# A change to a kernel

A Trainium2 kernel in raw Bass. Each change is traced through the code before it is run; then its result is given, and at the end why.

## The inputs

From the reference program:

~~~python
D_MODEL = 1024
BATCH = 1
SEQ = 128
DEPTH = 2
DEC_BATCH = 1
DEC_SEQ = 512
PAST_LEN = 128
GRID_W = 64
H_A = 4
D_A = 64
H_B = 4
D_B = 128
CONV_K = 5
CHUNK = 64
H_C = 4
D_C = 128
WIN_R = 8
WIN_C = 16
N_EXPERTS = 16
D_EXPERT = 1024
EC_FACTOR = 2
Q_BLOCK = 128
ROPE_BASE = 10000.0
EPS = 1e-6
NEG = -1e30
W_A = H_A * 2 * D_A
W_B = H_B * D_B
W_C = H_C * D_C
SPLIT_SIZES = (W_A, W_A, W_A,
               W_B, W_B, W_B, W_B,
               2 * H_B, 2 * H_B,
               W_C, W_C, W_C,
               D_MODEL, D_MODEL, D_MODEL)
D_IN = 3 * W_A + 4 * W_B + 4 * H_B + 3 * W_C + 3 * D_MODEL
kernel_name = 'hybrid_diffusion_prefix_trunk_step'
_drawn_inputs = setup_inputs
def setup_inputs(seed: int = 0) -> dict:
    key = jax.random.key(seed)
    keys = iter(jax.random.split(key, 40))
    def nrm(shape, scale):
        return jax.random.normal(next(keys), shape, jnp.float32) * scale
    D = D_MODEL
    dt = jnp.exp(jax.random.uniform(next(keys), (DEPTH, 2, H_B), jnp.float32, math.log(1e-3), math.log(1e-1)))
    return {
        'x_prompt': nrm((BATCH, SEQ, D), 1.0),
        'x_sample': nrm((DEC_BATCH, DEC_SEQ, D), 1.0),
        'c': nrm((DEC_BATCH, D), 1.0),
        'cache_diff_k': nrm((DEC_BATCH, DEPTH, PAST_LEN, H_A, 2 * D_A), 1.0),
        'cache_diff_v': nrm((DEC_BATCH, DEPTH, PAST_LEN, H_A, 2 * D_A), 1.0),
        'cache_na_k': nrm((DEC_BATCH, DEPTH, PAST_LEN, H_C, D_C), 1.0),
        'cache_na_v': nrm((DEC_BATCH, DEPTH, PAST_LEN, H_C, D_C), 1.0),
        'state_delta': nrm((DEC_BATCH, DEPTH, 2, H_B, D_B, D_B), 0.1),
        'c_ctx': nrm((D,), 1.0),
        'w_ada': nrm((DEPTH, D, 6 * D), 0.5 * D ** -0.5),
        'b_ada': nrm((DEPTH, 6 * D), 0.02),
        'g_norm1': 1.0 + nrm((DEPTH, D), 0.02),
        'g_norm2': 1.0 + nrm((DEPTH, D), 0.02),
        'w_in': nrm((DEPTH, D, D_IN), D ** -0.5),
        'conv_w': nrm((DEPTH, CONV_K, 3 * W_B), CONV_K ** -0.5),
        'a_log': jnp.log(jax.random.uniform(next(keys), (DEPTH, 2, H_B), jnp.float32, 1.0, 16.0)),
        'dt_bias': jnp.log(jnp.expm1(dt)),
        'g_onorm': 1.0 + nrm((DEPTH, D_B), 0.02),
        'lam_qk': nrm((DEPTH, 4, D_A), 0.1),
        'g_subln': 1.0 + nrm((DEPTH, 2 * D_A), 0.02),
        'rpb': nrm((DEPTH, H_C, 2 * WIN_R - 1, 2 * WIN_C - 1), 0.1),
        'w_br_a': nrm((DEPTH, W_A, D), W_A ** -0.5),
        'w_br_b': nrm((DEPTH, W_B, D), W_B ** -0.5),
        'w_br_c': nrm((DEPTH, W_C, D), W_C ** -0.5),
        'w_out': nrm((DEPTH, D, D), D ** -0.5),
        'w_router': nrm((DEPTH, D, N_EXPERTS), D ** -0.5),
        'w_e_gate': nrm((DEPTH, N_EXPERTS, D, D_EXPERT), D ** -0.5),
        'w_e_up': nrm((DEPTH, N_EXPERTS, D, D_EXPERT), D ** -0.5),
        'w_e_down': nrm((DEPTH, N_EXPERTS, D_EXPERT, D), D_EXPERT ** -0.5),
        'g_final': 1.0 + nrm((D,), 0.02),
    }
def setup_inputs(seed=0):
    import zlib
    import numpy as np
    out = dict(_drawn_inputs(seed))
    spreads = {}
    factors = {'cache_na_k': 3.719,
     'cache_na_v': 3.182,
     'state_delta': 3.342,
     'g_norm2': 6.615,
     'g_onorm': 8.0,
     'g_subln': 8.0,
     'rpb': 64.0,
     'g_final': 8.555}
    for name, (base, spread) in spreads.items():
        noise = np.random.default_rng([zlib.crc32(name.encode()), seed]).standard_normal(out[name].shape)
        drawn = base * np.exp(spread * noise) if base else spread * noise
        out[name] = __import__('jax').numpy.asarray(drawn.astype(out[name].dtype))
    for name, factor in factors.items():
        out[name] = (out[name] * factor).astype(out[name].dtype)
    return out
~~~

## The kernel

This version passes the check below. Parts that the changes do not touch are left out, as marked.

~~~python
import math
from contextlib import ExitStack
import numpy as np
import concourse.bass as bass
from concourse import mybir
F32 = mybir.dt.float32
U32 = mybir.dt.uint32
ALU = mybir.AluOpType
ACT = mybir.ActivationFunctionType
AX = mybir.AxisListType.X
P = 128
D = 1024
KD = D // P
# ... lines 14 to 37 left out
RING = 3
# ... lines 39 to 43 left out
UNITS_OF = dict(ada=0, fm=5, tm=5, br=5, late=0)
# ... lines 45 to 48 left out
for _s in [("va", 0), ("kc", 0), ("qc", 0), ("vc", 0), ("qa", 0), ("ka", 0)] + [("g" + b, i) for b in "ab" for i in (0, 1)]:
    if _a < 12:
        FILL += [("ada", _a), _s] + [("fold", _a)] * (_a % 4 == 3)
# ... lines 52 to 54 left out
SPILLED = [_f for _f in FILL if _f[0] not in ("ada", "fold")]
PLAN = [("ada", a) for a in range(4)] + [("qb", 0), ("kb", 0), ("vb", 0), ("zb", 0)]
PLAN += [_f for _f in FILL if _f[0] != "fold"] + LATE
PLAN += [("br" + b, i) for b in BRANCHES for i in (0, 1)] + [("wo", 0), ("wo", 1)]
def kind_of(name):
    return "ada" if name == "ada" else "late" if name == "gc" else "tm" if name in ("va", "vc") else "br" if name.startswith("br") else "fm"
CHUNK_AT, UNIT_AT = {}, {}
_u = 0
for _c, (_n, _i) in enumerate(PLAN):
    CHUNK_AT[_n, _i], UNIT_AT[_n, _i] = _c, _u
    _u += UNITS_OF[kind_of(_n)]
# ... lines 66 to 77 left out
MOE_DONE = {_m: _q + 1 + sum(_part == "d1" for _, _part in MOE[:_q + 1]) for _q, _m in enumerate(MOE)}
# ... lines 79 to 89 left out
def slot_of(c):
    l, q = c // LAYER_CHUNKS, c % LAYER_CHUNKS
    if q < PRE_CHUNKS:
        return q % RING, l * (PRE_CHUNKS // RING + NMOE // MRING) + q // RING + 1
    s, n = (q - PRE_CHUNKS) % MRING, (q - PRE_CHUNKS) // MRING + 1
    if s == RING:
        return s, l * (NMOE // MRING) + n
    return s, (l + 1) * (PRE_CHUNKS // RING) + l * (NMOE // MRING) + n
# ... lines 98 to 112 left out
def chunk_no(l, name, i=0):
    return l * LAYER_CHUNKS + CHUNK_AT[name, i]
def chunk_used(c):
    l, q = c // LAYER_CHUNKS, c % LAYER_CHUNKS
    if q < PRE_CHUNKS:
        name, i = PLAN[q]
        if name == "ada":
            return "ada_computed", ada_no(l, i) + 1
        if kind_of(name) == "late":
# ... lines 122 to 124 left out
        return "unit_computed", unit_no(l, name, i) + UNITS_OF[kind_of(name)]
# ... lines 126 to 133 left out
def constants():
# ... lines 135 to 145 left out
    for qt in (0, 1, NTS - 1):
# ... lines 147 to 149 left out
        masks.append(np.where((w >= cs) & (w < cs + WIN_C), 0.0, NEG))
# ... lines 151 to 156 left out
    ang = (pos[p // 32, :] * inv[p % quarter][:, None]).astype(np.float32)
    sign = np.where((p // quarter) % 2 == 0, -1.0, 1.0)[:, None]
    put("cos", np.cos(ang))
    put("sin", np.sin(ang) * sign)
    put("eps", np.full((P, 1), EPS))
# ... lines 162 to 181 stand in the diff
    unit = next(at)
    left = unit[3]
    for gap, n in GAPS.items():
        out[gap] = []
        for _ in range(n):
# ... lines 187 to 189 left out
            if left == 0:
                out[gap].append(unit[:3])
                unit = next(at, None)
# ... lines 193 to 201 left out
    out, at = {}, 0
# ... lines 203 to 242 left out
class Chain:
    def __init__(self, eng, sem):
        self.eng, self.sem, self.n = eng, sem, 0
    def mark(self, ins):
        ins.then_inc(self.sem, 1)
# ... lines 248 to 253 stand in the diff
def build(nc, A, O):
    with ExitStack() as ctx:
        sig = Signals(nc, ctx)
        def sb(name, words):
            return ctx.enter_context(nc.sbuf_tensor(name, [P, words], F32))
        xT = sb("xT", KD * T)[:, :].rearrange("p (k t) -> p k t", k=KD)
        hT = sb("hT", KD * T)[:, :].rearrange("p (k t) -> p k t", k=KD)
        ring = sb("ring", RING * 4096)[:, :].rearrange("p (s w) -> p s w", s=RING)
        ring = [ring[:, s, :] for s in range(RING)]
# ... lines 263 to 266 left out
        ccol = sb("ccol", 8 * KD + 6)
# ... lines 268 to 281 left out
        def at(off, shape):
            n = int(np.prod(shape))
            v = arena[:, off:off + n]
            if len(shape) == 2:
                v = v.rearrange("p (a b) -> p a b", a=shape[0])
            if len(shape) == 3:
                v = v.rearrange("p (a b c) -> p a b c", a=shape[0], b=shape[1])
            return v
# ... lines 290 to 305 left out
        lrow = [arena[:, 19968 + 1280 * i:21248 + 1280 * i] for i in range(2)]
        xl = arena[:, 22528:23808]
        GB, gL, gE = [[at(23808 + 1024 * a + 512 * i, (H, P)) for i in range(2)] for a in range(3)]
        XB, gN, gAT = GB[0:2], gL[0:2], gE[0:2]
        for a, bufs in enumerate((GB, gL, gE)):
            bufs += [at(19968 + 1024 * a + 512 * i, (H, P)) for i in range(2)]
# ... lines 312 to 317 stand in the diff
        ctok = [at(15360 + 1024 * i, (H, P)) for i in range(2)]
        cval = [at(15872 + 1024 * i, (H, P)) for i in range(2)]
        ckT = at(17408, (H, P))
        prob = [at(17920 + 1280 * i, (2, T)) for i in range(2)]
        comb = [at(20480 + 512 * i, (TS,)) for i in range(2)]
        combx = [at(21504 + 512 * i, (NTS, P)) for i in range(2)]
# ... lines 324 to 340 left out
        ring.append(at(15872, (4096,)))
# ... lines 342 to 358 left out
        W = [work[:, 512 * i:512 * i + 512] for i in range(6)]
# ... lines 360 to 410 left out
        def _(sp):
            def slot_free(c):
                if c == PRE_CHUNKS + RING or c == LAYER_CHUNKS + PRE_CHUNKS + RING:
                    sp.wait_ge(sig["rows_moved"], 16 * (MOVES * (c // LAYER_CHUNKS) + NT + 1))
                elif c >= RING:
                    name, value = chunk_used(slot_before(c))
                    sp.wait_ge(sig[name], value)
            def load(c, src, words=4096, n=512):
                slot_free(c)
                s = slot_of(c)[0]
                sp.dma_start(ring[s][:, 0:words].rearrange("p (k n) -> p k n", n=n), src)\
                    .then_inc(sig[f"chunk{s}_loaded"], 16)
            for l in range(DEPTH):
                def load_plan(q):
                    name, i = PLAN[q]
                    c = chunk_no(l, name, i)
                    if name == "ada":
# ... lines 428 to 430 left out
                    elif name == "wo":
                        load(c, A["w_out"][l].rearrange("(k p) n -> p k n", p=P)[:, :, 512 * i:512 * i + 512])
                    elif name.startswith("br"):
# ... lines 434 to 437 left out
                def store_plan(q):
# ... lines 439 to 442 left out
                    for j in range(5):
                        n = stage_no(name, i, j)
                        if n in ROTATED_AT:
                            continue
                        sp.wait_ge(sig["unit_emptied"], unit_no(l, name, i, j) + 1)
                        if kind_of(name) == "tm":
                            dst = to[:, 512 * j:512 * j + 512]
                        elif j:
# ... lines 451 to 494 left out
                sp.wait_ge(sig["mod_ready"], 6 * (l + 1))
# ... lines 496 to 525 left out
                for g in range(2, 6):
# ... lines 527 to 530 left out
                    back(flat(gsig[g]), "g" + BRANCHES[g // 2], g % 2, f"gate{g % 2}_loaded")
# ... lines 532 to 544 left out
        def _(pool):
# ... lines 546 to 548 left out
            for l in range(DEPTH):
# ... lines 550 to 572 left out
                def load_sums(m):
                    d, t = PAIRS[m]
                    pool.dma_start(GB[m % NBUF].rearrange("p h c -> p (h c)"),
                                   gscr[l, H * P * (NT * d + t):H * P * (NT * d + t + 1)].partition_broadcast(P))\
                        .then_inc(sig[f"sums{m % NBUF}_loaded"], 16)
# ... lines 578 to 612 left out
                for p in range(NG // 2):
                    for r, (name, j) in enumerate(ROTATED):
                        if ROTATED_IN[r] != p:
                            continue
# ... lines 617 to 626 left out
                for i, (kk, vv) in enumerate((("cache_diff_k", "cache_diff_v"), ("cache_na_k", "cache_na_v"))):
                    if i:
                        pool.wait_ge(sig["state_stored"], 32 * (l + 1))
                    pool.dma_start(ctok[i], A[kk][0, l]).then_inc(sig[f"cache{i}_loaded"], 16)
                    pool.dma_start(cval[i], A[vv][0, l]).then_inc(sig[f"cache{i}_loaded"], 16)
                pool.wait_ge(sig["scratch_moved"], 48 * (l + 1))
                def load_bias(h):
# ... lines 634 to 638 left out
                    for r in range(GROWS):
                        off = ((l * H + h) * (2 * WIN_R - 1) + WIN_R - 1 - r) * row + COLS - 1
                        pool.dma_start(bmt[h % 2][COLS * r:COLS * r + COLS, 0, :].rearrange("p (r x) -> p r x", r=GROWS),
                                       bass.AP(scr.tensor, off, [[RPW - 1, COLS], [row, GROWS], [1, WINK]]))\
                            .then_inc(sig[f"bias{h % 2}_loaded"], 16)
                def mask_bias(h):
                    b = bmt[h % 2]
                    raw = b[:, 0, :].rearrange("p (b a x) -> p a b x", b=NTS, a=2)
                    pool.wait_ge(sig[f"bias{h % 2}_loaded"], 16 * GROWS * (l * H // 2 + h // 2 + 1))
# ... lines 648 to 651 left out
                    for kind in range(3):
                        for half in range(2):
# ... lines 654 to 656 left out
                            if kind == 2 * half:
                                for s in range(2):
                                    x = slice(COLS // 2 * (1 - s), COLS // 2 * (2 - s))
                                    pool.tensor_tensor(out[:, 64 * s:64 * s + 64].rearrange("p (a b c) -> p a b c", a=2, b=NTS),
                                                       rel[:, :, :, x], mask[:, x].unsqueeze(1).unsqueeze(1)
                                                       .to_broadcast([P, 2, NTS, COLS // 2]),
                                                       ALU.add).then_inc(sig["bias_ready"], 1)
                            else:
                                pool.tensor_tensor(out.rearrange("p (a b c) -> p a b c", a=2, b=NTS), rel,
                                                   mask.unsqueeze(1).unsqueeze(1).to_broadcast([P, 2, NTS, COLS]), ALU.add)\
# ... lines 667 to 678 left out
                for half in range(2):
# ... lines 680 to 683 left out
                    pool.tensor_tensor(x, x, xtmpp[:, half], ALU.add).then_inc(sig["prompt_added"], 1)
# ... lines 685 to 687 left out
                for e in range(NE + 1):
                    if e < NE:
                        if e >= NROWS:
                            pool.wait_ge(sig["rows_turned"], l * NE + e - NROWS + 1)
                        pool.indirect_dma_start(picked[e % NROWS][0:SL, :], None, h2rows[l],
                                                bass.IndirectOffsetOnAxis(token[:, e:e + 1], 0))\
                            .then_inc(sig[f"rows{e % NROWS}_loaded"], 16)
# ... lines 695 to 697 left out
                    if e >= 2:
# ... lines 699 to 705 left out
                        pool.indirect_dma_start(moesum[l], bass.IndirectOffsetOnAxis(token[:, s:s + 1], 0),
                                                Y[s % NROWS][0:SL, :], None, compute_op=ALU.add)\
# ... lines 708 to 712 left out
        def _(pe):
# ... lines 714 to 720 left out
            def chunk_in(c):
                s, n = slot_of(c)
                pe.wait_ge(sig[f"chunk{s}_loaded"], 16 * n)
                return ring[s].rearrange("p (k n) -> p k n", n=512)
            def used(ins):
                ins.then_inc(sig["unit_computed"], 1)
            def project(l, name, i, src, kk=KD, wait=None, after=None):
                c = chunk_no(l, name, i)
                w = chunk_in(c)
                bank = begin(unit_no(l, name, i))
                for m in range(4):
                    for k in range(kk):
                        if wait and m == 0:
                            pe.wait_ge(*wait(k))
# ... lines 735 to 739 left out
                for m in range(4):
                    bank = begin(unit_no(l, name, i, 1 + m))
                    for k in range(kk):
                        if wait and m == 0:
                            pe.wait_ge(*wait(KD + k))
# ... lines 745 to 749 left out
            def ada(l, a):
                w = chunk_in(chunk_no(l, "ada", a))
                j, big = a % 4, W[1 if l and a < 4 else 5]
                if a >= 4 and j == 0:
                    pe.wait_ge(sig["mod_ready"], 6 * l + a // 2)
                for r in range(2):
                    for q in range(4):
                        at0 = 8 * (2 * q + r) + 6 - 2 * j
                        last = mm(big[32 * q:32 * q + 8, :], ccol[:, at0:at0 + 8], w[:, 2 * q + r, :],
                                  start=j == 0 and r == 0, stop=j == 3 and r == 1)
# ... lines 760 to 765 stand in the diff
                    last = mm(W[5][:, 8 * m:8 * m + 8], adarow[a >= 4][:, tile_t(m)], C("fold")[:, 0:8], start=True, stop=True)
                last.then_inc(sig["ada_computed"], 1)
                yield
            def modulate(l, a):
                for _ in ada(l, a):
                    pass
            def fill_rows(l, name, i):
                w = chunk_in(chunk_no(l, name, i))
                bank = begin(unit_no(l, name, i))
                for m in range(4):
                    for k in range(KD):
                        last = mm(bank[:, tile_t(m)], w[:, k, m * P:(m + 1) * P], hT[:, k, TS:T],
                                  start=k == 0, stop=k == KD - 1)
                        if m == 3 and k == KD - 1:
                            used(last)
                        if k % 4 == 3:
                            yield
                for m in range(4):
                    bank = begin(unit_no(l, name, i, 1 + m))
                    for k in range(KD):
                        last = mm(bank[:, :], w[:, k, m * P:(m + 1) * P], hT[:, k, 0:TS],
                                  start=k == 0, stop=k == KD - 1)
                        if k == KD - 1:
                            used(last)
                        yield
            def fill_tokens(l, name, i):
                w = chunk_in(chunk_no(l, name, i))
                for t in range(NT):
                    big = begin(unit_no(l, name, i, t))
                    for k in range(KD):
                        last = mm(big[:, :], hT[:, k, tile_t(t)], w[:, k, :], start=k == 0, stop=k == KD - 1)
                        if k == KD - 1:
                            used(last)
                        yield
            def late_units(l, i):
                for j in range(5):
                    n = 5 * (2 * l + i) + j
                    w = chunk_in(chunk_no(l, *LATE[i]))
                    if n:
                        pe.wait_ge(sig["late_emptied"], n)
                    for s in range(KD):
# ... lines 807 to 814 left out
                        if s == KD - 1:
                            last.then_inc(sig["late_computed"], 1)
                        yield
            def rows_of_16(banks, at0, k, start, stop):
                q = k % 4
                w = small[:, at0 + 16 * k:at0 + 16 * k + 32]
# ... lines 821 to 835 stand in the diff
                mm(W[1][:, 0:TP], ones[:, :], sqsum[:, TS:T], start=True, stop=False)
                pe.wait_ge(sig["squared"], KD * (n + 1))
                mm(W[0][:, :], ones[:, :], sqb[:, 1, 0:TS], start=False, stop=True)
                mm(W[1][:, 0:TP], ones[:, :], sqb[:, 1, TS:T], start=False, stop=True)\
                    .then_inc(sig["square_summed"], 1)
# ... lines 841 to 852 left out
            for l in range(DEPTH):
                if l == 0:
                    modulate(0, 3)
                    for _ in fold(0, 3):
# ... lines 857 to 885 left out
                for i, s in enumerate(("qb", "kb", "vb", "zb")):
# ... lines 887 to 891 left out
                    project(l, s, 0, hT, wait=(lambda k: (sig["h_ready"], 2 * l * KD + k + 1)) if i == 0 else None,
                            after=beside_gate if s == "zb" else None)
                fills = filler(l)
                def fill(gap):
                    for _ in range(GAPS[gap]):
                        next(fills, None)
# ... lines 898 to 971 left out
                for _ in fills:
                    pass
                for br in range(2):
# ... lines 975 to 979 left out
                    pe.wait_ge(sig[f"cache{br}_loaded"], 32 * (l + 1))
# ... lines 981 to 990 left out
                    def scores(i):
# ... lines 992 to 1001 left out
                        elif br:
                            q = aQ[:, h, tile_t(qt)]
                            mm(s[0][:, 2 * P:3 * P], q, ckT[:, h, :], start=True, stop=True)
                            for u in range(2):
                                for at_, k in columns(aK[:, h, 0:TS], (qt + u - 1) % NTS):
                                    last = mm(s[0][:, P * u + at_.start:P * u + at_.stop], q, k, start=True, stop=True)
# ... lines 1008 to 1057 left out
                    for i in range(NA):
                        if i == 0:
                            for _ in range(KD):
                                next(extra)
# ... lines 1062 to 1065 left out
                        if i and AUNITS[i][1] in (1, 2):
                            if AUNITS[i][1] == 1:
                                pe.wait_ge(sig["attn_out"], NPV * nb + AUNITS[i][0] + 1)
                            for _ in range(KD // 2):
                                next(extra)
# ... lines 1071 to 1087 left out
                for u in range(KD):
                    half, m = u // 4, u % 4
                    if m == 0:
                        wo.append(chunk_in(chunk_no(l, "wo", half)))
# ... lines 1092 to 1180 left out
                def turn_rows(e):
                    b = e % NROWS
                    pe.wait_ge(sig[f"rows{b}_loaded"], 16 * (l * len(range(b, NE, NROWS)) + e // NROWS + 1))
# ... lines 1184 to 1187 left out
                def expert_chunk(e, part):
                    n = moe_no(l, e, part)
                    w = chunk_in(l * LAYER_CHUNKS + PRE_CHUNKS + MOE_AT[e, part])\
# ... lines 1191 to 1193 left out
                    if half == 0 and l * NE + e:
                        if kind == "g":
                            pe.wait_ge(sig["hid_gated"], l * NE + e)
                        elif kind == "u":
# ... lines 1198 to 1288 left out
        def _(act):
# ... lines 1290 to 1292 left out
            for half in range(2):
                act.dma_start(xT[:, 4 * half:4 * half + 4, :], A["x"][:, 4 * half:4 * half + 4, :])\
                    .then_inc(sig[f"x{half}_loaded"], 16)
# ... lines 1296 to 1298 left out
            def emptied(ins):
                ins.then_inc(sig["unit_emptied"], 1)
# ... lines 1301 to 1304 left out
            def ada(l, a):
                act.wait_ge(sig["ada_computed"], ada_no(l, a) + 1)
                if a % 4 == 3:
                    a_(adarow[a >= 4], W[1 if l and a < 4 else 5][:, :], ACT.Copy).then_inc(sig["mod_ready"], 1)
            def fold(l, a):
                act.wait_ge(sig["ada_computed"], ada_no(l, a) + 2)
                a_(mod[:, 4 * a - 12:4 * a + 4, :].rearrange("p (j m) g -> p j m g", m=4),
                   W[5][:, 0:32].rearrange("p (m j g) -> p j m g", m=4, j=4), ACT.Copy).then_inc(sig["mod_ready"], 1)
# ... lines 1313 to 1340 left out
            for k in range(KD):
                if k % 4 == 0:
                    act.wait_ge(sig[f"x{k // 4}_loaded"], 16)
# ... lines 1344 to 1347 left out
            for l in range(DEPTH):
# ... lines 1349 to 1390 left out
                def keep_keys(t):
# ... lines 1392 to 1395 left out
                    ch.wait()
# ... lines 1397 to 1430 left out
                def square_out(i):
                    t = GROUPS[i][1]
                    act.wait_ge(sig["o_added"], NG * l + i + 1)
                    for h in range(H):
                        n = H * (NT * l + [g[1] for g, add in zip(GROUPS, ADDS) if add].index(t)) + h
# ... lines 1436 to 1465 left out
                for br in range(2):
# ... lines 1467 to 1475 left out
                    def exps(i):
# ... lines 1477 to 1489 left out
                        elif br == 0:
# ... lines 1491 to 1510 left out
                    def copy_out(h):
# ... lines 1512 to 1515 left out
                        elif br:
# ... lines 1517 to 1549 left out
                for b, s in enumerate(BRANCHES):
                    for half in range(2):
# ... lines 1552 to 1555 left out
                        act.wait_ge(sig[f"gate{half}_loaded"], 16 * (3 * l + b + 1))
# ... lines 1557 to 1576 left out
                def route(i, tiles, cols, bank, sums):
# ... lines 1578 to 1580 left out
                    a_(rstd[:, tiles], sums[:, 0:tiles.stop - tiles.start], ACT.Sqrt, bias=eps, scale=1.0 / D)\
# ... lines 1582 to 1658 left out
        def _(dve):
            v_ = nc.vector
            ch = Chain(dve, sig["vec_chain"])
            TT, TSC, STT = v_.tensor_tensor, v_.tensor_scalar, v_.scalar_tensor_tensor
# ... lines 1663 to 1670 left out
            def add_square(n, k, words=T):
                if 1 <= k < KD - 1:
# ... lines 1673 to 1676 left out
                    TT(total, total if k > 1 else sqb[:, 0, 0:words], sqb[:, k % 2, 0:words], ALU.add)\
                        .then_inc(sig["square_added"], 1)
            def norm_scale(g, col):
                cols = GRP[g][1]
                for k in range(KD):
                    STT(hT[:, k, cols], xT[:, k, cols], col(k, g), rt[:, 0, cols], ALU.mult, ALU.mult)\
# ... lines 1683 to 1690 left out
            v_.memset(ccol[:, :], 0.0).then_inc(sig["cond_cleared"], 1)
            dve.wait_ge(sig["consts_loaded"], 16)
            for l in range(DEPTH):
# ... lines 1694 to 1701 left out
                dve.wait_ge(sig["mod_ready"], 6 * l + 2)
                ch.link(TT(mod[:, 0:16, :], mod[:, 0:16, :],
                           vcol[:, 0:16].unsqueeze(2).to_broadcast([P, 16, 2]), ALU.add))
                ch.link(STT(amod[:, 0], mod[:, 8:16, :], 1.0, vcol[:, V_G1:V_G1 + 8].unsqueeze(2).to_broadcast([P, KD, 2]),
                            ALU.add, ALU.mult))
# ... lines 1707 to 1712 left out
                for a, b in ((0, 2), (TS + 2, TS + 6), (T + 6, T + 8)):
                    ch.mark(v_.memset(pre[:, :, a:b], 0.0))
                for s in range(2):
                    ins = v_.memset(state[2 + s], 0.0)
                    if s:
                        ins.then_inc(sig["state_zeroed"], 1)
                ch.wait()
                for i, s in enumerate(("qb", "kb", "vb")):
                    for h in range(H):
# ... lines 1722 to 1728 left out
                        for j in range(1, CONV):
                            last = STT(dst, src[:, j:j + T + 4], taps[j], dst, ALU.mult, ALU.add)
# ... lines 1731 to 1737 left out
                ch.mark(v_.tensor_copy(by_tile(beta), ab[:, :, 8:16].rearrange("p t (d h) -> p t d h", d=2)))
                ch.link(TT(by_tile(gt1), ab[:, :, 0:8].rearrange("p t (d h) -> p t d h", d=2),
                           dtb.unsqueeze(1).to_broadcast([P, NT, 8]).rearrange("p t (d h) -> p t d h", d=2), ALU.add))
                STT(gt2, gt1, -1.0, gt1, ALU.mult, ALU.max).then_inc(sig["dt_abs"], 1)
                dve.wait_ge(sig["rates_ready"], 2 * l + 2)
                ch.mark(TSC(beta, beta, 1.0, None, ALU.add))
                ch.link(STT(gt1, gt1, 0.0, gt2, ALU.max, ALU.add))
                for d in range(2):
                    g, x = [y[:, 20 * d:20 * d + 20].rearrange("p (t h) -> p t h", t=NT) for y in (gg, gt1)]
                    last = STT(g, x, -1.0, nega[:, 4 * d:4 * d + 4].unsqueeze(1).to_broadcast([P, NT, H]), ALU.mult, ALU.mult)
                last.then_inc(sig["g_ready"], 1)
                ch.mark(v_.reciprocal(beta, beta))
# ... lines 1750 to 1760 left out
                ch.mark(TSC(ssq, ssq, EPS, P * EPS, ALU.add, ALU.mult))
                ch.link(TSC(ssk, ssk, EPS, None, ALU.add))
# ... lines 1763 to 1765 left out
                def differences(m):
                    d, t = PAIRS[m]
                    n, p = 2 * NT * l + m, m % NBUF
                    dve.wait_ge(sig[f"sums{p}_loaded"], 16 * (pairs_on(p) * l + m // NBUF + 1))
# ... lines 1770 to 1772 left out
                    STT(gL[p], heads(C("tri")[:, (1 - d) * P:(2 - d) * P]), FAR, gE[p], ALU.mult, ALU.add)\
                        .then_inc(sig["gdiff_ready"], 1)
                    STT(gE[p], heads(C("strict")[:, d * P:(d + 1) * P]), -FAR, gE[p], ALU.mult, ALU.add)\
                        .then_inc(sig["gdiff_ready"], 1)
                def lower(m):
# ... lines 1778 to 1781 left out
                    ch.mark(TT(gL[p], gL[p], h4(W[2 * (t % 2)]), ALU.mult))
                    TT(gE[p], gE[p], h4(W[2 * (t % 2) + 1]), ALU.mult).then_inc(sig["lower_ready"], 1)
                    ch.wait()
# ... lines 1785 to 1802 left out
                for j in range(NB - 1, 0, -1):
                    row = lrow[j % 2][:, 0:NM * j].rearrange("p (m c) -> p m c", c=j)
                    prod = xl[:, 0:NM * j].rearrange("p (m c) -> p m c", c=j)
                    ch.mark(TT(prod, row, Xc[:, :, j:j + 1].to_broadcast([P, NM, j]), ALU.mult))
                    if j > 1:
                        ch.mark(spread_row(j - 1))
                    ch.wait()
# ... lines 1810 to 1821 left out
                ch.mark(TT(bk1.rearrange("p (d c) -> p d c", d=2), beta.rearrange("p (d c) -> p d c", d=2), both(rk), ALU.mult))
                ch.link(TT(bexp, bk2, eg, ALU.mult))
                dve.wait_ge(sig["vtok_ready"], NT * (l + 1))
                def rotate(hook):
                    for (name, j), part in ROTATIONS[hook]:
# ... lines 1827 to 1830 left out
                            if n:
                                dve.wait_ge(sig["rotated"], n)
                            ch.link(v_.stream_shuffle(rot, x, [(i + 16) % 32 for i in range(32)]))
                        elif part == 1:
                            ch.mark(TT(rot, rot, C("sin"), ALU.mult))
                        elif part == 2:
# ... lines 1837 to 1847 stand in the diff
                        TT(gVB[a], gVB[a], gKB[a], ALU.subtract).then_inc(sig["v_ready"], 1)
                    for a, (d, t, st) in enumerate(two):
                        dve.wait_ge(sig["s_computed"], 6 * n + a + 3)
# ... lines 1851 to 1856 stand in the diff
                        last = v_.tensor_copy(gV[a], h4(W[a]))
# ... lines 1858 to 1863 stand in the diff
                        for a in range(2):
                            r = block_rows(a, s)
# ... lines 1866 to 1871 stand in the diff
                        spread_inverse(2 * p + 3)
                    rotate((p, 5))
                    dve.wait_ge(sig["av_computed"], 2 * n + 1)
                    for a, (d, t, st) in enumerate(two):
                        for h in range(H):
                            last = STT(st[:, h, :], st[:, h, :], of(egl, d, t)[:, h:h + 1], W[a][:, tile_t(h)], ALU.mult, ALU.add)
                        last.then_inc(sig["state_updated"], 1)
                    dve.wait_ge(sig["av_computed"], 2 * n + 2)
                    ch.wait()
                    for a, (d, t, st) in enumerate(two):
                        ch.link(TT(gO[a], gO[a], h4(W[2 + a]), ALU.add))
                        ot = otok[:, t, :].rearrange("p (h c) -> p h c", h=H)
                        if ADDS[2 * p + a]:
                            dve.wait_ge(sig["o_added"], 2 * n + a)
                            TT(ot, ot, gO[a], ALU.add).then_inc(sig["o_added"], 1)
# ... lines 1887 to 1891 left out
                STT(orms, orms, 1.0 / P, ssq, ALU.mult, ALU.add).then_inc(sig["token_sums"], 1)
# ... lines 1893 to 1898 left out
                for h in range(H):
# ... lines 1900 to 1902 left out
                    STT(obT[:, h, 0:TS], W[b][:, :], gcol, obT[:, h, 0:TS], ALU.mult, ALU.mult)
                    STT(obT[:, h, TS:T], W[b + 1][:, 0:TP], gcol, obT[:, h, TS:T], ALU.mult, ALU.mult)\
# ... lines 1905 to 1907 left out
                v_.tensor_reduce(lam4[:, 0:2], lq.rearrange("p (a b c) -> p a b c", a=2, b=2)[:, :, 0, :], AX, ALU.add)\
                    .then_inc(sig["lam_dots"], 1)
                for br in range(2):
                    nb = 2 * l + br
                    if br:
                        dve.wait_ge(sig["mod_ready"], 6 * (l + 1))
                        ch.link(TT(mod[:, 16:48, :], mod[:, 16:48, :],
                                   vcol[:, 16:48].unsqueeze(2).to_broadcast([P, 32, 2]), ALU.add))
                        STT(amod[:, 1], mod[:, 32:40, :], 1.0, vcol[:, V_G2:V_G2 + 8].unsqueeze(2).to_broadcast([P, KD, 2]),
                            ALU.add, ALU.mult).then_inc(sig["mod2_ready"], 1)
                    if br == 0:
                        dve.wait_ge(sig["lam_exp"], l + 1)
                        ch.link(TT(lamc, lam4[:, 3:4], lam4[:, 2:3], ALU.subtract))
                        ch.link(TSC(lamc, lamc, -lam0, None, ALU.add))
                    def maxima(i):
# ... lines 1923 to 1926 left out
                        if h < 0:
                            m = mxp.rearrange("p (g c) -> p g c", c=2)
                            if br == 0:
                                ch.mark(v_.tensor_reduce(m[:, :, 1], h4(s[2]), AX, ALU.max))
# ... lines 1931 to 1934 left out
                        elif br == 0:
# ... lines 1936 to 1938 left out
                        else:
# ... lines 1940 to 1943 left out
                            ch.mark(STT(near[:, 0:2 * P], s[0][:, 0:2 * P], P ** -0.5, bmt[h % 2][:, TAIL[qt], :],
                                        ALU.mult, ALU.add))
# ... lines 1946 to 1948 left out
                    def combine(i):
# ... lines 1950 to 1956 left out
                        if h < 0:
# ... lines 1958 to 1962 left out
                            if br == 0:
                                ch.link(TSC(cfg[:, :, 1], cfg[:, :, 1], lamc, None, ALU.mult))
                                ch.mark(TT(cm, pc[1], cols4(cfg[:, :, 1]), ALU.mult))
                                ch.link(TT(pc[0], pc[0], cols4(cfg[:, :, 0]), ALU.mult))
                                TT(cm, pc[0], cm, ALU.add).then_inc(sig["probs_ready"], 1)
# ... lines 1968 to 1971 left out
                        if br == 0:
                            ch.link(v_.reciprocal(cf[p], rs[p][:, 0:2]))
                            ch.link(TSC(prob[p][:, 1, :], prob[p][:, 1, :], cf[p][:, 1:2], lamc, ALU.mult, ALU.mult))
                            ch.mark(STT(x, prob[p][:, 0, CTX[0]], cf[p][:, 0:1], prob[p][:, 1, CTX[1]], ALU.mult, ALU.add))
                            STT(comb[p], prob[p][:, 0, MAIN[0]], cf[p][:, 0:1], prob[p][:, 1, MAIN[1]], ALU.mult, ALU.add)\
                                .then_inc(sig["probs_ready"], 1)
                        else:
                            ch.link(v_.reciprocal(cf[p][:, 0:1], rs[p][:, 0:1]))
                            ch.mark(TSC(x, prob[p][:, 0, 2 * P:3 * P], cf[p][:, 0:1], None, ALU.mult))
# ... lines 1981 to 1988 left out
                    ch.wait()
                def scale_sub(h):
# ... lines 1991 to 1994 left out
                    STT(oaT[:, h, :], oaT[:, h, :], vcol[:, V_GS:V_GS + 1], rt1[:, h, :], ALU.mult, ALU.mult)\
                        .then_inc(sig["sub_scaled"], 1)
                dve.wait_ge(sig["late_stored"], 160 * (l + 1))
                for b in range(3):
                    for half in range(2):
                        def merge(dst, gate, prod):
                            if b == 0:
                                TT(dst, gate, prod, ALU.mult).then_inc(sig["merged_ready"], 1)
                            else:
                                ch.link(TT(prod, gate, prod, ALU.mult))
                                TT(dst, dst, prod, ALU.add).then_inc(sig["merged_ready"], 1)
# ... lines 2006 to 2015 left out
                ch.mark(v_.memset(wr2[:, 2 * KD * NE:], 0.0))
                for g in range(2):
                    ch.mark(TT(wsh[:, :, g, :], wrt, mod[:, 24:32, g].unsqueeze(2).to_broadcast([P, KD, NE]), ALU.mult))
                ch.wait()
                v_.tensor_reduce(wsum, wsh.rearrange("p k g e -> p g e k"), AX, ALU.add)
# ... lines 2021 to 2024 left out
                ch.mark(v_.memset(best[0:NE, SL:SL + 16], 0.0))
                ch.link(v_.memset(slot[0:NE, SL:SL + 16], 0.0))
                dve.wait_ge(sig["x_moved"], 16 * (2 * l + 2))
                for u in range(KD):
                    dve.wait_ge(sig["unit_emptied"], wo_unit(l, u // 4, u % 4) + 1)
                    x = xT[:, u, 0:TS]
                    TT(x, x, xtmp[:, u % 2, :], ALU.add).then_inc(sig["x_added"], 1)
                    add_square(2 * l + 1, u, TS)
                def route(i, tiles):
# ... lines 2034 to 2043 left out
                    ch.link(TT(lg, lg, added, ALU.add))
                    ch.link(v_.tensor_reduce(sof[:, tiles], lg, AX, ALU.max))
                    TT(lg, lg, spread(sof), ALU.subtract).then_inc(sig["logits_shifted"], 1)
                def shares(i, tiles):
# ... lines 2048 to 2050 left out
                    ch.link(v_.tensor_reduce(sof[:, tiles], aff[:, tiles, :], AX, ALU.add))
# ... lines 2052 to 2074 left out
                TSC(slot[0:NE, SLS:SL], rank[:, SLS:SL], float(TS), None, ALU.add).then_inc(sig["slots_ready"], 1)
# ... lines 2076 to 2089 left out
                def modulate_rows(e):
# ... lines 2091 to 2093 left out
                    for b in range(2):
                        turned = W[b][:, 0:4 * (SLS + SLOTP)].rearrange("p (k s) -> p k s", k=4)
                        for g, cols in groups:
                            scale = amod[:, 1, 4 * b:4 * b + 4, g].unsqueeze(2).to_broadcast([P, 4, cols.stop - cols.start])
                            ch.mark(TT(x[:, 4 * b:4 * b + 4, cols], turned[:, :, cols], scale, ALU.mult))
                    ch.wait()
                    for g, cols in groups:
                        add = mod[:, 24:32, g].unsqueeze(2).to_broadcast([P, KD, cols.stop - cols.start])
                        last = TT(x[:, :, cols], x[:, :, cols], add, ALU.add)
                    last.then_inc(sig["xe_ready"], 1)
                def copy_rows(e):
# ... lines 2105 to 2110 left out
                    for c in range(4):
                        r = slice(SLOTP * c, SLOTP * c + SLOTP)
                        STT(y[SLS:SLS + SLOTP, 256 * c:256 * c + 256], W[5][r, 0:256], gpro[r, e:e + 1], gatep[r, :],
                            ALU.mult, ALU.mult)
                    dve.wait_ge(sig["moe_computed"], moe_no(l, e, "d1") + 1)
                    for half in range(2):
                        r = slice(SLS * half, SLS * half + SLS)
                        STT(y[0:SLS, 512 * half:512 * half + 512], W[2][r, :], gsam[r, e:e + 1], gates[r, :],
# ... lines 2119 to 2142 left out
            def finish(t):
                dve.wait_ge(sig["tokens_rooted"], 2 * DEPTH + t + 1)
                ch.link(v_.reciprocal(orms[:, t:t + 1], orms[:, t:t + 1]))
                STT(ysum[t], ysum[t], orms[:, t:t + 1], frow, ALU.mult, ALU.mult).then_inc(sig["y_ready"], 1)
            dve.wait_ge(sig["vectors_loaded"], 16 * DEPTH + 16)
            dve.wait_ge(sig["scattered"], 16 * SUMS * DEPTH)
            for t in range(NT):
                for half, bank in enumerate(last_banks(t)):
                    dve.wait_ge(sig["sum_turned"], (KD + 2) * (DEPTH - 1) + 2 * t + half + 1)
                    x = ysum[t][:, 512 * half:512 * half + 512]
                    last = TT(x, bank[:, :], x, ALU.add)
# ... lines 2154 to 2179 left out
def kernel(**inputs):
    import concourse.bacc as bacc
    from concourse.bass_utils import run_bass_kernel_spmd
# ... lines 2183 to 2192 left out
    return tuple(r.results[0][f"out_{name}"] for name, _ in _OUTS)
~~~

## The check

Each version is built for the chip and then run in the instruction-level simulator with its race detector on. The run must end, and the outputs must be finite and agree with the reference within bounds. A version can fail by a data race, a semaphore race, a deadlock, NaN or inf, wrong values, a read of memory that it has not written, or a refusal by the build. The simulator fills memory that was never written with NaN and refuses most reads of bytes that still belong to an earlier tile. The race detector takes semaphore waits and drains, with what follows from them, as order. Queue order serves between TensorE's matmuls and transposes, except in the row-tile case below; on another engine it does not order a compute instruction's write after an earlier compute instruction's read, whatever the distance. It also counts as data races, when nothing orders them, two engines on one PSUM bank and 32-partition quadrant, reads included; two matmuls from different row tiles of one tiling mode into one bank and quadrant; and two Pool instructions in which different Q7 cores both read or both write the same 16 partitions, the cores being counted from each operand's start partition. A wait on an engine's compute instruction covers its earlier compute instructions. Most reads of SBUF or PSUM bytes last written under another tensor's name are refused, padding included.

## Change 1, to the kernel above

~~~diff
--- before.py
+++ after.py
@@ -162,20 +162,30 @@
     c[:, CSTW + D:] = np.arange(T)
     put("fold", (np.arange(P)[:, None] % 32 == np.arange(NE)[None, :]) * 1.0)
     return c
+SUMMED = 8
+SUM_AT = {(0, 1): [(0, 4)], (0, 2): [(0, 9)], (0, 3): [(0, 3)], (0, 5): [(1, 4)],
+          (1, 0): [(1, 4)], (1, 1): [(1, 4)], (1, 2): [(1, 4)], (1, 3): [(2, 4)], (1, 4): [(2, 4)], (1, 5): [(2, 4)],
+          (2, 0): [(2, 4)], (2, 3): [(3, 4)], (2, 4): [(3, 4)], (2, 5): [(3, 4)], (3, 0): [(3, 4)]}
 NSTAGE = 8
 STEPS = (9, 8, 8, 8, 8, 8)
 GAPS = {("kv", 3): 3, ("kv", 4): 3} | {("pp", _t): 11 for _t in range(5)} | {"inverse": 90}
 GAPS |= {(_i, _j): _q for _i in range(5) for _j, _q in enumerate(STEPS)}
 GAPS |= {("o", _h): 8 if _h == 4 else 3 for _h in (4, 0, 1, 2, 3)}
 def fill_units():
-    units = []
+    units, summed = [], None
     for name, i in FILL:
-        if name == "ada":
+        if name == "ada" and i >= SUMMED:
+            summed = i
+        elif name == "ada":
             units.append((name, i, 0, 2))
         elif name == "fold":
             units.append((name, i, 0, 1))
         else:
-            units += [(name, i, j, 8) for j in range(5)]
+            units += [(name, i, j, 8) for j in range(2)]
+            if summed:
+                units.append(("ada", summed, 0, 1))
+                summed = None
+            units += [(name, i, j, 8) for j in range(2, 5)]
     return units
 def drains():
     at, left, out = iter(fill_units()), 0, {}
@@ -248,6 +258,8 @@
         self.n += 1
     def wait(self):
         self.eng.wait_ge(self.sem, self.n)
+    def wait_last_but_one(self):
+        self.eng.wait_ge(self.sem, self.n - 1)
     def link(self, ins):
         self.mark(ins)
         self.wait()
@@ -312,6 +324,7 @@
         gcT = at(25344 + 1024, (P,))[0:2 * NT * H, :]
         gVB, gV, gZT, gO = [[at(o, (H, P)) for o in (19968 + 1024 * i, 20480 + 1024 * i if i < 3 else 17408)] for i in range(4)]
         gKB, gKD = gV, gVB
+        held, unitcol = at(17920, (512,)), at(18432, (15,))
         aV = at(12800, (NT, BR))
         Q = [at(5120, (H, T)), at(7680, (H, T))]
         K = [at(10240, (H, T)), xflat[:, H * T:2 * H * T].rearrange("p (h t) -> p h t", h=H)]
@@ -760,6 +773,16 @@
                     if r == 1:
                         last.then_inc(sig["ada_computed"], 1)
                     yield
+            def ada_summed(l, a):
+                w = chunk_in(chunk_no(l, "ada", a))
+                j = a % 4
+                if j == 0:
+                    pe.wait_ge(sig["mod_ready"], 6 * l + a // 2)
+                pe.wait_ge(sig["block_summed"], 2 * ((12 - SUMMED) * l + a - SUMMED + 1))
+                for g in range(2):
+                    q, r = 2 * (j % 2) + g, 2 * j + g
+                    last = mm(W[5][32 * q:32 * q + 8, :], unitcol[:, 7 - r:15 - r], w[:, g, :], start=j < 2, stop=j >= 2)
+                last.then_inc(sig["ada_computed"], 1)
             def fold(l, a):
                 pe.wait_ge(sig["mod_ready"], 6 * l + a // 4 * 2 + 1)
                 for m in range(4):
@@ -821,15 +844,23 @@
                 mm(banks[0][32 * q:32 * q + 32, :], w, hT[:, k, 0:TS], start=start, stop=stop)
                 return mm(banks[1][32 * q:32 * q + 32, 0:TP], w, hT[:, k, TS:T], start=start, stop=stop)
             def filler(l):
+                summed = None
                 for name, i in FILL:
-                    if name == "ada":
+                    if name == "ada" and i >= SUMMED:
+                        summed = i
+                    elif name == "ada":
                         yield from ada(l, i)
                     elif name == "fold":
                         yield from fold(l, i)
-                    elif kind_of(name) == "tm":
-                        yield from fill_tokens(l, name, i)
                     else:
-                        yield from fill_rows(l, name, i)
+                        pieces = (fill_tokens if kind_of(name) == "tm" else fill_rows)(l, name, i)
+                        for _ in range(2 * KD):
+                            yield next(pieces)
+                        if summed:
+                            ada_summed(l, summed)
+                            summed = None
+                            yield
+                        yield from pieces
             def norm_sum(n):
                 pe.wait_ge(sig["square_added"], SQADDS * (n + 1))
                 mm(W[0][:, :], ones[:, :], sqsum[:, 0:TS], start=True, stop=False)
@@ -1837,11 +1868,41 @@
                             ch.link(TT(x, x, C("cos"), ALU.mult))
                         else:
                             TT(x, x, rot, ALU.add).then_inc(sig["rotated"], 1)
+                def sum_block(a):
+                    s, n = slot_of(chunk_no(l, "ada", a))
+                    w = ring[s].rearrange("p (k n) -> p k n", n=512)
+                    dve.wait_ge(sig[f"chunk{s}_loaded"], 16 * n)
+                    for k in range(KD):
+                        c = [ccol[:, 8 * k + 6 + g:8 * k + 7 + g] for g in range(2)]
+                        if k == 0:
+                            ch.mark(v_.tensor_scalar(held, w[:, 0, :], c[1], None, ALU.mult))
+                            yield
+                            ch.mark(v_.tensor_scalar(w[:, 0, :], w[:, 0, :], c[0], None, ALU.mult))
+                            yield
+                            continue
+                        for g in range(2):
+                            ch.wait_last_but_one()
+                            ins = STT(w[:, g, :], w[:, k, :], c[g], held if k == 1 and g else w[:, g, :], ALU.mult, ALU.add)
+                            if k == KD - 1:
+                                ins.then_inc(sig["block_summed"], 1)
+                            else:
+                                ch.mark(ins)
+                            yield
+                v_.memset(unitcol, 0.0).then_inc(sig["column_set"], 1)
+                dve.wait_ge(sig["column_set"], 2 * l + 1)
+                v_.memset(unitcol[:, 7:8], 1.0).then_inc(sig["column_set"], 1)
+                sums = [sum_block(a) for a in range(SUMMED, 12)]
+                def sum_some(p, at_):
+                    for a, count in SUM_AT.get((p, at_), ()):
+                        ch.wait()
+                        for _ in range(count):
+                            next(sums[a], None)
                 for p in range(NG // 2):
                     n = NG // 2 * l + p
                     two = [(d, t, state[d + (2 if t == NTS else 0)]) for d, t in GROUPS[2 * p:2 * p + 2]]
                     for a, (d, t, st) in enumerate(two):
                         ch.mark(TT(gVB[a], vtok[:, t, :].rearrange("p (h c) -> p h c", h=H), cols4(of(bk1, d, t)), ALU.mult))
+                    sum_some(p, 0)
                     for a, (d, t, st) in enumerate(two):
                         dve.wait_ge(sig["s_computed"], 6 * n + a + 1)
                         ch.link(TT(gKB[a], h4(W[a]), cols4(of(bexp, d, t)), ALU.mult))
@@ -1851,6 +1912,7 @@
                         last = TT(gO[a], h4(W[2 + a]), cols4(of(eg, d, t)), ALU.mult)
                     last.then_inc(sig["v_ready"], 1)
                     rotate((p, 1))
+                    sum_some(p, 1)
                     dve.wait_ge(sig["v_computed"], 5 * n + 2)
                     dve.wait_ge(sig["v_ready"], 7 * n + 3)
                     for a in range(2):
@@ -1858,6 +1920,7 @@
                     last.then_inc(sig["v_ready"], 1)
                     for a, (d, t, st) in enumerate(two):
                         ch.mark(TT(gKD[a], ktok[:, t, :].rearrange("p (h c) -> p h c", h=H), cols4(of(kds, d, t)), ALU.mult))
+                    sum_some(p, 2)
                     dve.wait_ge(sig["v_ready"], 7 * n + 4)
                     for s in range(1, 4):
                         dve.wait_ge(sig["v_computed"], 5 * n + s + 2)
@@ -1866,6 +1929,7 @@
                             last = TT(gV[a][r], gV[a][r], h4(W[3 + (s == 2)])[r], ALU.subtract)
                         last.then_inc(sig["v_ready"], 1)
                         rotate((p, 1 + s))
+                        sum_some(p, 2 + s)
                     if 2 * p + 2 < NG:
                         dve.wait_ge(sig["s_computed"], 6 * n + 6)
                         spread_inverse(2 * p + 2)
~~~

### Trace

1. The hunks in order.
 - Constants: `SUMMED = 8` and the table `SUM_AT`. `fill_units` replaces the units of ada 8..11 by one unit inside the next chunk.
 - `Chain.wait_last_but_one`: waits `vec_chain` ≥ n-1.
 - New arena views: `held` (words 17920..18432) and `unitcol` (18432..18447).
 - PE `ada_summed`: reads `unitcol` and ring blocks 0 and 1, writes PSUM `W[5]`, waits `block_summed`, increments `ada_computed`.
 - PE `filler`: places `ada_summed` after 2*KD = 16 pieces of the following chunk.
 - DVE `sum_block`: scales and adds ring blocks in place, with semaphores `block_summed` and `chunk{s}_loaded`. `unitcol` is set under `column_set`.
 - DVE `sum_some(p, at_)`: five call sites in the group loop.

2. Does the fill table still agree with the generator? Units are 8 steps each, so two units are 16 steps, then one step for ada. `filler` yields 16 pieces and then one bare yield. `fill_rows` gives 4*2 = 8 yields for its first unit and 8 for its second; `fill_tokens` gives 8 per tile. These agree.

3. Does `ada_summed` put the numbers in the right rows? The old code used `at0 = 8*(2q+r)+6-2j`, so condition g landed in row 2j+g of each quadrant. The new slice `unitcol[:, 7-r:15-r]` has its 1.0 at slice column r = 2j+g. For r=0 the slice is 7..15 and for r=7 it is 0..8, both inside 15 columns. Quadrants are j=8%4=0: 0,1; j=1: 2,3; j=2: 0,1; j=3: 2,3. `start=j < 2` opens each quadrant once, and each matmul writes 8 rows, so rows 0..7 are all defined. Fold adds over p%32, which recovers every row. The rows match.

4. Are the counts right? `ada_computed` gains one per block, as before. Each block gives `block_summed` 2, and PE waits 2*(4l+a-7): 2, 4, 6, 8 in layer 0 and 10 first in layer 1. Steps per block are 2 + 7*2 = 16. `SUM_AT` gives block 0: 4+9+3 = 16; block 1: 4+4+4+4; block 2: 4*4; block 3: 4*4. All four finish.

5. Is `unitcol` ordered? The memset increments `column_set` to 2l+1, DVE waits for that, and the second memset of column 7 follows. PE's later wait on `block_summed` is on a later DVE instruction, and a wait covers earlier ones. That orders PE's read. Some users of arena words 17920 onward, such as `prob`, are printed, but every other alias is not visible.

6. Are the operands legal? `tensor_scalar` and `STT` take `[P,1]` fp32 columns of `ccol`, with 512-word SBUF operands starting at partition 0. The Vector engine accepts them. `ccol` has been read by PE for ada blocks whose result came back through `mod_ready`, on which DVE waited, so its values are in place.

7. First trip of `sum_block(8)`, at `sum_some(0, 1)` with count 4. `ch.wait()` comes first; let n = N. Instruction A, `held = w0*c1`, is marked N+1. Instruction B, `w0 = w0*c0`, is marked N+2. A reads w0 and B writes it with no wait between them. B also reads w0 itself, a shape that `differences` has with `gE[p]`; under the stated rule this is already suspect, but the verdict need not rest on it.

8. Third step of the same call: k=1, g=0. `ch.wait_last_but_one()` waits for N+1, which is A only. The instruction is `STT(w[:, 0, :], w[:, 1, :], c[0], w[:, 0, :])`, because `held` is chosen only when g=1. It reads w0, which B wrote immediately before under mark N+2. Does anything else wait for B? `sum_some` calls `ch.wait()` only once before its four `next` calls, and the generator only yields between B and this STT. Nothing does. This is a read after write, and also a write after write, between adjacent Vector instructions. The Trainium skill's VectorE page says DRAIN does not make a same-engine read after write safe: the tail of a tile just written is read stale unless a semaphore or an intervening op stands between.

9. A middle trip: k=2, g=0 follows marks S10 (N+3) and S11 (N+4). The wait covers S10, the writer of w0. For g=1 the wait covers S11. The lag of one works for k = 2..6, because the two accumulators alternate. At k=1 it is wrong for g=0, since A and B were issued in the order held, then w0.

10. The last trip, k=7. S70 waits for n-1, which is S60, the writer of w0; good. S70 increments `block_summed` and is not marked, so n does not move. S71 again waits for S60 only, yet it reads w1, which S61 wrote under mark n. In `(0, 3): [(0, 3)]` the three steps are S61, S70, S71 with no `ch.wait()` between. This is a second unordered read, with one instruction in between.

11. Could a block be split so that a full wait falls between B and S10? Blocks 1, 2 and 3 open with count 4 at (0,5), (1,3) and (2,3), so A, B, S10 and S11 always run together. Step 8 recurs in every block of both layers.

12. Could it deadlock earlier? DVE waits `chunk{s}_loaded` for ada 8 at (0,1), and PE needs `block_summed` in its fills. The gap placement depends on left-out PE lines, so no cycle can be shown. The slot is reloaded only after `ada_computed`, which follows the sum, so the reuse is ordered.

13. Weighing. Algebra, rows and counts hold. The fault met first is in `sum_block` at k=1, g=0 in layer 0: the wait covers `held` but not the scaled w0. It is present on every schedule, and k=7, g=1 repeats the pattern. With race detection on, the forecast is a data race reported on the ring slot; wrong values would be only its consequence.

Verdict before the run: it fails with a data race (chance of passing: 7 in 100).

### Result

The version failed with a data race.

~~~text
RaceCondition: Single-core race (core 0)
READ(ring) without proper synchronization with prior op WRITE(ring) which is DVE instruction #341, but this READ is only synchronized with DVE instructions through #340.
Prior Instruction I-17495 : DVE TensorScalarPtr out=[dt.float32@ring_set+4096:[[12288, 128], [1, 512]]] in=[dt.float32@ring_set+4096:[[12288, 128], [1, 512]], dt.float32@ccol_set+6:[[70, 128], [1, 1]]] op0=AluOpType.mult reverse0=False op1=AluOpType.bypass reverse1=False apply_transpose=False is_tensor_scalar_addr=False is_scalar_tensor_tensor=False is_tensor_tensor_scan=False negate_second_output=False  update:S[vec_chain]++1
Current Instruction I-17497 : DVE TensorScalarPtr wait:S[vec_chain]>=204 out=[dt.float32@ring_set+4096:[[12288, 128], [1, 512]]] in=[dt.float32@ring_set+4608:[[12288, 128], [1, 512]], dt.float32@ccol_set+14:[[70, 128], [1, 1]], dt.float32@ring_set+4096:[[12288, 128], [1, 512]]] op0=AluOpType.mult reverse0=False op1=AluOpType.add reverse1=False apply_transpose=False is_tensor_scalar_addr=False is_scalar_tensor_tensor=True is_tensor_tensor_scan=False negate_second_output=False  update:S[vec_chain]++1
~~~

## Trying a fix

Step 8: DVE #341 (I-17495) scales w0 at `ring_set+4096`; I-17497 reads it after `vec_chain` 204, which reaches only #340, `held`. Step 10 covers k=7, g=1. Same slip: the w0 scale overwrites what #340 reads, and k=1, g=1 overwrites w1, which I-17497 reads. All need full waits.

~~~diff
--- before.py
+++ after.py
@@ -1878,9 +1878,13 @@
                             ch.mark(v_.tensor_scalar(held, w[:, 0, :], c[1], None, ALU.mult))
                             yield
+                            ch.wait()
                             ch.mark(v_.tensor_scalar(w[:, 0, :], w[:, 0, :], c[0], None, ALU.mult))
                             yield
                             continue
                         for g in range(2):
-                            ch.wait_last_but_one()
+                            if k in (1, KD - 1):
+                                ch.wait()
+                            else:
+                                ch.wait_last_but_one()
                             ins = STT(w[:, g, :], w[:, k, :], c[g], held if k == 1 and g else w[:, g, :], ALU.mult, ALU.add)
                             if k == KD - 1:
~~~

At k=1 the full wait covers both scalings and the earlier read of w1; at k=7 it covers the last marked write of w1. For k=2 to 6 the lag of one still names the same accumulator's last write. The new waits concern only earlier marked DVE instructions, so they add no cycle and no count. What remains is a fault hidden by the first one: a left-out user of words 17920 to 18447, or a fill gap that asks for `block_summed` too early. Chance of passing: 83 in 100.

The patched version passed the check.

The run confirms that the patched version passes in the simulator; it was not run on a chip. The patch cures the fault, but the full wait at k=7, g=0 is more order than needed: n-1 already names the last w0 write. "All need full waits" rests, for those two, on the check's wording. The kernel before the change, which passed, has the same shape in `differences`: one `STT` reads `gE[p]` and the next overwrites it in place with no wait between. So those two waits may be more than the check asks, and "All need full waits" is not shown for them. The lag stays for k=2 to 6.

## Why change 1 failed

A DVE read needs a wait or an explicit drain that reaches the writer; the message applies this rule to two DVE instructions. Before the change nothing here needed such a wait: DVE did not touch the ada blocks, and PE took their sums in PSUM.

Chip harm is unsettled. The Trainium skill's VectorE page measures a same-engine read of a just-written tile's tail as stale without a semaphore; here the next instruction rereads all 512 words of the block, and no chip run shows what it gets. For the k=7 pair one DVE instruction intervenes, which that page says removes the effect.

The trace in hindsight. The forecast was right, and step 8 decided it. One step is false: step 1 counts five call sites of `sum_some` in the group loop, but the diff adds four, `(p, 0)`, `(p, 1)`, `(p, 2)` and `(p, 2 + s)`, the last run for s = 1 to 3, which makes six calls a trip. Nothing later rests on that count. The second fault, step 10, holds on a recount and is closed in the patched version by the full wait at k = KD - 1.

Step 7's doubt, A reading w0 and B overwriting it with no wait, is closed in the patched version by the added `ch.wait()`. The failing run's message named the later read and not that overwrite. Steps 5 and 12 left aliases and gap placement to unprinted lines; the passing run found no fault there.

To carry over. When a chained wait is loosened to the last mark but one, list writer and reader for the first and last trips separately: a prologue in another order, or a final instruction that increments a different semaphore, shifts which write the count covers.
